# A change to a kernel

A Trainium2 kernel in raw Bass. Each change is traced through the code before it is run; then its result is given, and at the end why.

## The inputs

From the reference program:

~~~python
D_MODEL = 1024
BATCH = 1
SEQ = 256
DEPTH = 1
CHUNK = 64
N_ATTN_HEADS = 8
HEAD_DIM = 64
ATTN_WIDTH = N_ATTN_HEADS * HEAD_DIM
CONV_GROUPS = 8
CONV_WIDTH_CH = 512
CONV_K = 3
Q_BLOCK = 128
FFN_HIDDEN = int(math.ceil(8 * D_MODEL / 3 / 256) * 256)
RMS_EPS = 1e-6
_COLS = [ATTN_WIDTH, ATTN_WIDTH, ATTN_WIDTH, N_ATTN_HEADS,
         CONV_WIDTH_CH, CONV_WIDTH_CH, CONV_WIDTH_CH,
         D_MODEL, D_MODEL]
IN_COLS = sum(_COLS)
_SPLITS = list(np.cumsum(_COLS)[:-1])
MEM_LEN = 256
RET_HEADS = 4
RET_HEAD_DIM = 128
RET_WIDTH = RET_HEADS * RET_HEAD_DIM
DIFF_HEADS = 4
DIFF_HALF_DIM = 64
DIFF_V_DIM = 2 * DIFF_HALF_DIM
DIFF_WIDTH = DIFF_HEADS * DIFF_V_DIM
MIX_WIDTH = RET_WIDTH + DIFF_WIDTH
IN_COLS_2 = 4 * RET_WIDTH + 3 * DIFF_WIDTH
MEM_HEADS = 4
MEM_HEAD_DIM = D_MODEL // MEM_HEADS
D_FF = 2816
CHUNK_2 = 128
EPS = 1e-6
NEG_BIG = -1e30
_drawn_inputs = setup_inputs
def setup_inputs(seed=0):
    out = dict(first_inputs(seed))
    for name, value in second_inputs(seed + 1).items():
        if name != "x":
            out[name + "_2"] = value
    return out
def setup_inputs(seed=0):
    import zlib
    import numpy as np
    out = dict(_drawn_inputs(seed))
    spreads = {}
    factors = {'norm_ffn1_2': 8.0,
     'norm_mix_2': 4.164,
     'ret_norm_2': 8.0,
     'diff_q_norm_2': 8.0,
     'diff_k_norm_2': 8.0,
     'diff_norm_2': 64.0,
     'norm_mem_q_2': 8.0,
     'norm_mem_kv_2': 8.0,
     'mem_q_norm_2': 8.0,
     'mem_k_norm_2': 8.0,
     'norm_ffn2_2': 26.08,
     'norm_out_2': 8.384}
    for name, (base, spread) in spreads.items():
        noise = np.random.default_rng([zlib.crc32(name.encode()), seed]).standard_normal(out[name].shape)
        drawn = base * np.exp(spread * noise) if base else spread * noise
        out[name] = __import__('jax').numpy.asarray(drawn.astype(out[name].dtype))
    for name, factor in factors.items():
        out[name] = (out[name] * factor).astype(out[name].dtype)
    return out
~~~

## The kernel

This version passes the check below. Parts that the changes do not touch are left out, as marked.

~~~python
from contextlib import ExitStack
import concourse.bass as bass
from concourse import mybir
F32 = mybir.dt.float32
F32R = mybir.dt.float32r
ALU = mybir.AluOpType
ACT = mybir.ActivationFunctionType
AX = mybir.AxisListType.X
P = 128
T = 256
D = 1024
KD = D // P
# ... lines 13 to 17 left out
LAM_INIT = 0.2
# ... lines 19 to 22 left out
DQ, DK, DV, RQ, RK, RV, RG = 102, 104, 106, 108, 110, 112, 114
# ... lines 24 to 36 left out
def through_banks(chunks, first=0):
# ... lines 38 to 51 left out
S_FFN0, S_FFN1, S_MIX2, S_MEMQ, S_FFN2, S_OUT = range(6)
LAST = [OUT1 + 4, FFN[0] + FFN_CHUNKS, FFN[1] + FFN_CHUNKS, OUT2 + 4, OUTM + 4, FFN[2] + FFN_CHUNKS]
# ... lines 54 to 66 stand in the diff
            return ctx.enter_context(nc.sbuf_tensor(name, shape, dt))
        def sem(name):
            return ctx.enter_context(nc.semaphore(name))
        def shared(*parts):
            with ExitStack() as turn:
                return [turn.enter_context(nc.sbuf_tensor(name, shape, dt)) for name, shape, dt in parts]
# ... lines 73 to 75 left out
        q_hi, mem_k_lo = sb("q_hi", [P, KD, T], F32R), sb("mem_k_lo", [P, KD, T], F32R)
# ... lines 77 to 83 left out
        act_both = sb("act_both", [P, KD, 2, T], F32R)
        act_hi, act_lo = act_both[:, :, 0, :], act_both[:, :, 1, :]
        mix_hi = sb("mix_hi", [P, KD, T], F32R)
        mix_lo = sb("mix_lo", [P, KD, T], F32R)
        ffn_hi = sb("ffn_hi", [P, 2, T], F32R)
        ffn_lo = sb("ffn_lo", [P, 2, T], F32R)
        last_hi = sb("last_hi", [P, 2, T], F32R)
        last_lo = sb("last_lo", [P, 2, T], F32R)
        rs = sb("rs", [P, T])
        diag = sb("diag", [P, 2, P])
        norms = sb("norms", [P, 100])
        sq_out = sb("sq_out", [P, 512])
        h_sq = sb("h_sq", [P, 2, T])
# ... lines 97 to 111 stand in the diff
        idle = L0[:, 0, :]
        gain_rows = k_T[:, :, :].rearrange("p a b -> p (a b)")
        m_n = gate[:, 8:16, :].rearrange("p a b -> p (a b)").rearrange("p (t d) -> p t d", t=2)
        mem_nat = L1[:, :, :].rearrange("p a b -> p (a b)").rearrange("p (t d) -> p t d", t=2)
# ... lines 116 to 123 stand in the diff
        mem_blocks = v_flat.rearrange("p (k n) -> p k n", k=KD)
        k_flat = k_mem[:, :, :].rearrange("p a b -> p (a b)")
# ... lines 126 to 130 left out
        sel = table[:, 0:4, :].rearrange("p a b -> p (a b)").rearrange("p (h m) -> p h m", h=8)
        sel_r = mix_hi[:, 4:8, :].rearrange("p a b -> p (a b)").rearrange("p (h m) -> p h m", h=8)
# ... lines 133 to 140 stand in the diff
        raw_dq_both = gate[:, 8:12, :].rearrange("p a b -> p (a b)").rearrange("p (k n) -> p k n", k=8)
        k_n = [gate[:, 2 * t:2 * t + 2, :].rearrange("p a b -> p (a b)") for t in range(2)]
        rq_T, rk_T = gate[:, 8:12, :], gate[:, 12:16, :]
        rv_tok = [forget[:, 2 * t:2 * t + 2, :].rearrange("p a b -> p (a b)") for t in range(2)]
# ... lines 145 to 149 left out
        unused = [gate[:, 8:12, :], gate[:, 12:16, :]]
# ... lines 151 to 161 stand in the diff
        last_sums = norms[:, 0:3]
# ... lines 163 to 172 left out
        lam, lam_e, lam_p = small[:, 1:2], small[:, 2:4], small[:, 4:6]
        up_banks, gate_banks = (ctx.enter_context(nc.psum_tensor(n, [P, 2, 512], F32)) for n in ("up_banks", "gate_banks"))
        bank = [x[:, i, :] for x in (up_banks, gate_banks) for i in range(2)]
        bank += [ctx.enter_context(nc.psum_tensor(f"bank{i}", [P, 512], F32))[:, :] for i in range(4, 8)]
        pair = [b.rearrange("p (a t) -> p a t", a=2) for b in bank]
        quad = [b.rearrange("p (a t) -> p a t", a=4) for b in bank]
        UP, SUM, AUX, ACC = 0, 2, 3, 4
        gate_halves, up_halves = (x[:, :, :].rearrange("p m (s t) -> p m t s", s=2) for x in (gate_banks, up_banks))
        SCORES, TURN, VALUES = (ACC, ACC + 1, UP, UP + 1), (ACC + 2, SUM, SUM, UP), (ACC + 3, AUX, AUX, UP + 1)
        TURN_Q = (SUM, AUX, ACC, ACC + 1)
        MEM_TURN = (SUM, AUX, UP, UP + 1)
        DIFF_OUT, RET_OUT = (ACC + 3, SUM), (SUM, AUX)
# ... lines 185 to 188 left out
        const_landed, par_landed = sem("const_landed"), sem("par_landed")
# ... lines 190 to 205 left out
        zeroed, par_turned, par_ready = sem("zeroed"), sem("par_turned"), sem("par_ready")
        x_turned, x_done = sem("x_turned"), sem("x_done")
        act_hi_done, act_lo_done = sem("act_hi_done"), sem("act_lo_done")
        aux_done, aux_free = sem("aux_done"), sem("aux_free")
# ... lines 210 to 215 left out
        rsum_done, rmean_done, rsq_done, rd_done = sem("rsum_done"), sem("rmean_done"), sem("rsq_done"), sem("rd_done")
# ... lines 217 to 223 stand in the diff
        mixhi_done, mixlo_done = sem("mixhi_done"), sem("mixlo_done")
# ... lines 225 to 232 left out
        lam_done, lamx_done = sem("lam_done"), sem("lamx_done")
# ... lines 234 to 265 left out
        def parameter_rows(engine, r, n, src, cols=P, at=0):
            engine.dma_start(par_rows[r:r + n, at:at + cols], src).then_inc(par_landed, 16)
        def parameters(engine):
            engine.wait_ge(zeroed, 3)
# ... lines 270 to 297 left out
        def _(sp):
            def slot(c):
                return c % RING
            def free(c):
                if isinstance(c, int) and c < RING:
                    return
                sp.wait_ge(lo_done, c - RING + 1)
# ... lines 305 to 317 left out
            def norm_rows(name):
                sp.dma_start(gain_rows[:, :], a[name][0:1, :].to_broadcast([P, D])).then_inc(rows_landed, 16)
# ... lines 320 to 341 left out
            def x_part(i):
                cols = slice(256 * i, 256 * i + 256)
                sp.dma_start(x_n[:, :, cols], a["x"][0].rearrange("(t p) d -> p t d", p=P)[:, :, cols]).then_inc(x_landed[i], 16)
            def first_weights(i, at, width, done):
                cols = slice(at, at + width)
                sp.dma_start(first_rows_of(stage, i)[:, :, cols],
# ... lines 348 to 354 left out
            x_part(2)
# ... lines 356 to 362 stand in the diff
            rows(V, w_in, 0, 4, 1024, 512, slot(V))
            parameters(sp)
            rows(V + 1, w_in, 512, 4, 1024, 512, slot(V + 1))
            more_parameters(sp)
            for r in range(0, P, 32):
                sp.dma_start(sel[r:r + 32, :, :], a["consts"][0:32, C_END:C_END + 1024].rearrange("p (h m) -> p h m", h=8)
# ... lines 369 to 378 left out
            for i in range(4):
                rows(BR0 + i, a["w_branch"][0, i % 2], 0, 4, 512 * (i // 2), 512, slot(BR0 + i))
                if i == 1:
                    sp.wait_ge(y_done, 4)
                    sp.wait_ge(z_done, 2)
# ... lines 384 to 386 left out
            sp.wait_ge(pv_done, 4)
# ... lines 388 to 394 left out
            sp.wait_ge(m_gained, 4)
            norm_rows("norm_ffn_post")
            def key_blocks(j):
                if j == 0:
                    sp.wait_ge(kscaled_done, 4)
# ... lines 400 to 409 left out
            def diff_query_blocks():
                wait_read(sp, DQ + 1)
# ... lines 412 to 443 left out
        def _(pe):
            def three(dst, w, lo_w, x, lo_x, first, last, group=True):
                pe.matmul(dst, w, x, start=first, stop=False, skip_group_check=not group)
                pe.matmul(dst, w, lo_x, start=False, stop=False, skip_group_check=not group)
                return pe.matmul(dst, lo_w, x, start=False, stop=last, skip_group_check=not group)
# ... lines 449 to 470 left out
            def first_part():
# ... lines 472 to 481 left out
                for k in range(2):
                    for m in range(2):
                        pe.matmul(dst[:, m, :], wl[:, k, m * P:m * P + P], act_hi[:, k, :], start=False, stop=False,
                                  skip_group_check=True)
            def first_queries(i, j, ready, low_ready):
# ... lines 487 to 489 left out
                for k in range(2):
                    pe.wait_ge(act_lo_done, 2 * i + k + 1)
                    for m in range(2):
                        w = wh[:, k, 256 * j + m * P:256 * j + m * P + P]
                        pe.matmul(dst[:, m, :], w, act_hi[:, 2 * i + k, :], start=i == 0 and k == 0 and m == 0, stop=False,
                                  skip_group_check=True)
# ... lines 496 to 537 left out
            def up_blocks(c):
# ... lines 539 to 541 left out
                for m in range(2):
# ... lines 543 to 551 left out
                    for k in range(KD):
                        mm = pe.matmul(bank[UP + m][:, T:2 * T], wl[:, k, ms], act_hi[:, k, :], start=False, stop=k == KD - 1,
                                       skip_group_check=True)
# ... lines 555 to 586 left out
            def factor_rows(i, to):
                pe.wait_ge(diag_done, i + 1)
                for t in range(2):
                    mm = pe.matmul(bank[to][:, t * P:t * P + P], ones, diag[:, t, :], start=True, stop=True)
                mm.then_inc(rows_done, 1)
            def turn_x(n, h):
                for p in (2 * h, 2 * h + 1):
                    for t in range(2):
                        pe.wait_ge(x_done, 4 * n + 2 * h + max(t, p % 2) + 1)
                        for m in range(2):
                            d0 = (2 * p + m) * P
                            mm = pe.transpose(pair[ACC + p][:, m, t * P:t * P + P], x_n[:, t, d0:d0 + P], ident)
                    mm.then_inc(x_turned, 1)
# ... lines 600 to 606 stand in the diff
                    pe.wait_ge(lg_free, first + g - 2)
# ... lines 608 to 621 stand in the diff
                wh = w_hi[:, c % RING, :].rearrange("p (k n) -> p k n", k=2)
                wl = w_lo[:, c % RING, :].rearrange("p (k n) -> p k n", k=2)
                down_product(wh, wl, hid_hi, hid_lo, first, done, cleared, cleared_before, between)
            def down_product(wh, wl, hid_hi, hid_lo, first, done=None, cleared=None, cleared_before=0, between=None, order=range(4)):
                for q in order:
# ... lines 627 to 630 left out
                    ts, ns = slice(q % 2 * P, q % 2 * P + P), slice(512 * (q // 2), 512 * (q // 2) + 512)
# ... lines 632 to 742 left out
            for i in (2, 3):
                hi_ready, lo_ready = ((half_hi_done, 3), (half_lo_done, 3)) if i == 2 else ((hi_done, 4), (lo_done, 4))
# ... lines 745 to 751 stand in the diff
            up_tok(V, act_hi, act_lo, 0)
            pe.wait_ge(par_landed, 16 * 24)
# ... lines 754 to 790 stand in the diff
            def turn_probs(e, tile, src, maps, e0):
# ... lines 792 to 794 left out
                for i in range(4):
                    mm = pe.transpose(quad[ACC + (e - e0) % 4][:, i, :], src(maps + i), ident)
                mm.then_inc(tp_done, 1)
# ... lines 798 to 803 stand in the diff
                turn_probs(e, 1, lambda m: L1[:, m, k0:k0 + P], 4 * (e % 2), 0)
# ... lines 805 to 807 left out
            for b in range(4):
                own = [slice(64 * i, 64 * i + 64) for i in range(2)]
                vs = [slice(b * P + 64 * i, b * P + 64 * i + 64) for i in range(2)]
                for i in range(2):
                    pe.matmul(pair[ACC + b][own[i], 0, :], v_tok[:, 0, vs[i]], p_T0[:, 2 * b + i, :],
# ... lines 813 to 878 left out
            def turn_diff_keys(t):
                pe.wait_ge(kn_done, t + 1)
                aux(A_DK[t])
                for h in range(4):
                    mm = pe.transpose(quad[AUX][:, h, :], k_n[t][:, h * P:h * P + P], ident)
                mm.then_inc(aux_done, 1)
# ... lines 885 to 887 left out
            turn_diff_keys(1)
# ... lines 889 to 899 stand in the diff
            turn_probs(6, 2, lambda m: L0[:, 2 * m, :], 0, 6)
# ... lines 901 to 906 left out
            for t in range(2):
                for h in range(4):
                    hs = slice(h * P, h * P + P)
# ... lines 910 to 921 left out
            for t in range(2):
# ... lines 923 to 925 left out
                else:
                    pe.wait_ge(aux_free, A_DK[1] + 1)
# ... lines 928 to 1036 left out
        def _(act):
            copy, table_exp = ACT.Copy, ACT.Exp
# ... lines 1039 to 1049 left out
            def gained(gains, col, turned, after, blocks=range(KD)):
                for b in blocks:
# ... lines 1052 to 1054 left out
                    act.activation(act_hi[:, b, :], pair[ACC + b // 2][:, b % 2, :], copy,
                                   scale=gains[:, col + b:col + b + 1]).then_inc(act_hi_done, 1)
# ... lines 1057 to 1090 left out
            def feed_forward(f):
# ... lines 1092 to 1095 left out
                def hidden_hi(t, i, after, to):
# ... lines 1097 to 1099 left out
                    act.activation(to, h_T, copy).then_inc(ffn_hi_done, 1)
# ... lines 1101 to 1118 left out
            act.wait_ge(zeroed, 2)
# ... lines 1120 to 1126 left out
            def first_hi(i, at, width, ready, done):
                act.wait_ge(ready, 16)
                cols = slice(at, at + width)
                act.activation(first_rows_of(w_hi, i)[:, :, cols], first_rows_of(stage, i)[:, :, cols], copy).then_inc(done, 1)
# ... lines 1131 to 1145 left out
            first_gained(3)
            deviation(N_X0)
# ... lines 1148 to 1158 stand in the diff
            act.wait_ge(fz_done, 1)
            act.activation(fe, fe, table_exp).then_inc(fexp_done, 1)
            scaled_tok(V, 1, v_tok[:, 1, :], factors[N_X0])
# ... lines 1162 to 1176 stand in the diff
            exps(0, L0, P)
# ... lines 1178 to 1183 left out
            def conv_hi(b):
                act.wait_ge(y_done, b + 1)
                if b == 0:
                    act.wait_ge(aux_done, A_F + 1)
                act.activation(mix_hi[:, b, :], y_T[:, b % 2, :], copy).then_inc(mixhi_done, 1)
            def keep_probs(e, to):
                act.wait_ge(tp_done, e + 1)
                act.activation(to, quad[ACC + (e if e < 6 else e - 6) % 4], copy).then_inc(tp_free, 1)
            hi(16)
# ... lines 1193 to 1198 stand in the diff
            for e in range(2, 4):
# ... lines 1200 to 1208 left out
            act.wait_ge(lg_done, 8)
# ... lines 1210 to 1215 left out
            for b in range(4):
                act.wait_ge(pv_done, b + 1)
                act.activation(mix_hi[:, 4 + b, :], pair[ACC + b][:, 0, :], copy).then_inc(mixhi_done, 1)
# ... lines 1219 to 1233 left out
            def merged_hi(b):
                act.wait_ge(merged_turned, b // 2 + 1)
                act.activation(act_hi[:, b, :], pair[UP + b // 2 % 2][:, b % 2, :], copy).then_inc(act_hi_done, 1)
# ... lines 1237 to 1245 left out
            def key_read(p, t):
                src = token_result(act, MEMK + 2 * p, t)
# ... lines 1248 to 1253 left out
                act.activation(raw_k[:, t, 512 * p:512 * p + 512], src, copy).then_inc(up_free_act, 1)
            for b in range(KD):
# ... lines 1256 to 1261 left out
                act.activation(mix_hi[:, b, :], k_mem[:, b, :], copy,
                               scale=par[:, G_MEMKV + b:G_MEMKV + b + 1]).then_inc(mem_hi_done, 1)
# ... lines 1264 to 1316 left out
            def diff_query_in(t):
                src = token_result(act, DQ, t)
                act.activation(q_sq[t][:, :, :].rearrange("p a b -> p (a b)"), src, ACT.Square).then_inc(dqsq_done, 1)
                act.activation(raw_dq[t], src, copy).then_inc(up_free_act, 1)
            def diff_key_in(t):
                src = token_result(act, DK, t)
# ... lines 1323 to 1363 left out
            def head_sums(bank_, t, to, place, done, function, shift=None):
                for h in range(4):
                    i = slice(4 * t + h, 4 * t + h + 1)
                    bias = 0.0 if shift is None else shift[:, i]
# ... lines 1368 to 1424 left out
            def query_in(p, t):
                src = token_result(act, MEMQ + 2 * p, t)
# ... lines 1427 to 1440 left out
            def mem_exps(h):
                act.wait_ge(max_done, 4 + h + 1)
                for t in range(2):
                    i = 2 * h + t
                    e = act.activation(p_mem[:, i, :], pair[SCORES[h]][:, t, :], table_exp, bias=nmax[:, i:i + 1],
                                       scale=q_f[:, i:i + 1], accum_out=psum_[:, i:i + 1])
# ... lines 1447 to 1530 left out
        def _(dve):
            steps = [0]
            def then(ins):
                steps[0] += 1
                ins.then_inc(dve_step, 1)
                dve.wait_ge(dve_step, steps[0])
# ... lines 1537 to 1561 left out
            def spread(n):
# ... lines 1563 to 1565 left out
                for t in range(2):
                    ins = dve.tensor_scalar(diag[:, t, :], ident, factors[n][:, t:t + 1], None, ALU.mult)
                ins.then_inc(diag_done, 1)
            def residual(s, q, scale=None):
                src, x = quarter(dve, s, q), of_x(x_n, q)
                if scale is None:
                    dve.tensor_tensor(x, src, x, ALU.add).then_inc(x_done, 1)
                else:
                    dve.scalar_tensor_tensor(x, src, scale, x, ALU.mult, ALU.add).then_inc(x_done, 1)
            def after_norm(n, s, rows):
# ... lines 1576 to 1583 left out
                for q in range(4):
                    x, t = of_x(x_n, q), q % 2
                    dve.scalar_tensor_tensor(x, of_x(m_n, q), factors[n][:, t:t + 1], x, ALU.mult, ALU.add).then_inc(x_done, 1)
# ... lines 1587 to 1603 left out
            def softmax_max(tile, L, nk):
                o = 8 * (tile % 2)
                dve.wait_ge(dve_step, steps[0])
                dve.tensor_reduce(nmax[:, o:o + 8], L[:, :, 0:nk], AX, ALU.max, negate=True).then_inc(max_done, 1)
            def inverse_sums(tile):
                o = 8 * (tile % 2)
                dve.wait_ge(exp_done, tile + 1)
                then(dve.reciprocal(prec[:, o:o + 8], psum_[:, o:o + 8]))
                return o
            def read_scores(g, first):
                qt, b = g // 4, g % 4
                nk = P * (qt + 1)
                L = L1 if qt else L0
                dve.wait_ge(lg_done, first + g + 1)
# ... lines 1618 to 1623 stand in the diff
                    else:
                        ins = dve.scalar_tensor_tensor(L[:, m, :], src, diff_f[:, 8 * qt + m:8 * qt + m + 1],
                                                       alibi[:, b, T - nk:T], ALU.mult, ALU.add)
                ins.then_inc(lg_free, 1)
                dve.wait_ge(lg_free, first + g + 1)
            def gate_sum(done):
                dve.wait_ge(used, done)
                dve.tensor_reduce(g_s, gate_halves, AX, ALU.add).then_inc(gate_read, 1)
            def feed_forward(f, extra=None, then_low=None):
                base = FFN[f]
                def gate_part(t, i):
# ... lines 1635 to 1640 left out
                    dve.tensor_tensor(g_s, g_s, over(rs), ALU.mult).then_inc(gate_scaled, 1)
                def silu_part(t, i):
                    dve.wait_ge(silu_done, t + (f * PAIRS + i + 1))
                    dve.tensor_tensor(silu, silu, over(rs), ALU.mult).then_inc(silu_scaled, 1)
                def up_part(t, i, chunk, to=ffn_lo[:, :, :], of=ffn_hi[:, :, :]):
                    n = f * PAIRS + i + 1
                    dve.wait_ge(used, t * 3 + (chunk + 1))
                    dve.tensor_reduce(u_s, up_halves, AX, ALU.add).then_inc(up_read, 1)
# ... lines 1649 to 1652 left out
                    dve.tensor_tensor(to, h_T, of.bitcast(F32), ALU.subtract).then_inc(ffn_lo_done, 1)
# ... lines 1654 to 1678 left out
            dve.tensor_copy(first_gain[:, :], bank[ACC + 2][:, 0:KD]).then_inc(gain_done, 1)
            def first_lo(i, at, width, ready, done):
                dve.wait_ge(*ready)
                cols = slice(at, at + width)
                dve.tensor_tensor(first_rows_of(w_lo, i)[:, :, cols], first_rows_of(stage, i)[:, :, cols],
                                  first_rows_of(w_hi, i)[:, :, cols].bitcast(F32), ALU.subtract).then_inc(done, 1)
            def first_gained(part):
                for m in range(2):
                    b = 2 * part + m
                    dve.wait_ge(act_hi_done, b + 1)
                    dve.scalar_tensor_tensor(act_lo[:, b, :], pair[ACC + m][:, 0, :], first_gain[:, b:b + 1],
                                             act_hi[:, b, :].bitcast(F32), ALU.mult, ALU.subtract).then_inc(act_lo_done, 1)
# ... lines 1691 to 1709 left out
            lo(3)
# ... lines 1711 to 1717 stand in the diff
                dve.wait_ge(first_done, c - Q + 1)
                dve.scalar_tensor_tensor(q_T[:, b:b + 2, :], pair[FIRST_BANKS[c]], 0.125, over(rs), ALU.mult, ALU.mult
                                         ).then_inc(up_free, 1)
            def key_block(b):
# ... lines 1722 to 1725 left out
                dve.tensor_reduce(k_T[:, b, :], bank[FIRST_BANKS[(K + b // 2, b % 2)]].rearrange("p (s t) -> p t s", s=2),
                                  AX, ALU.add).then_inc(up_free, 1)
# ... lines 1728 to 1735 left out
            dve.tensor_tensor(k_T[:, :, :], k_T[:, :, :], over(rs, 4), ALU.mult)
            dve.wait_ge(par_turned, 1)
            dve.tensor_copy(par[:, :], bank[SUM][:, 0:P]).then_inc(par_ready, 1)
            dve.wait_ge(par_ready, 1)
            dve.tensor_tensor(lam_p[0:64, 0:1], par[0:64, LAMQ:LAMQ + 1], par[0:64, LAMK:LAMK + 1], ALU.mult)
            dve.tensor_tensor(lam_p[64:P, 1:2], par[64:P, LAMQ:LAMQ + 1], par[64:P, LAMK:LAMK + 1], ALU.mult
# ... lines 1742 to 1772 stand in the diff
                read_scores(g, 0)
            softmax_max(0, L0, P)
            scaled(HC + 1, hc_T[:, 1, :, :], rs, 13)
# ... lines 1776 to 1780 left out
            def normal(tile, L, nk):
# ... lines 1782 to 1796 left out
            def conv_lo(b):
                dve.wait_ge(mixhi_done, b + 1)
                dve.tensor_tensor(mix_lo[:, b, :], y_T[:, b % 2, :], mix_hi[:, b, :].bitcast(F32), ALU.subtract
# ... lines 1800 to 1803 left out
            normal(1, L1, T)
# ... lines 1805 to 1810 stand in the diff
            conv_lo(2)
# ... lines 1812 to 1815 left out
            for b in range(4):
                dve.wait_ge(mixhi_done, 4 + b + 1)
                dve.tensor_tensor(mix_lo[:, 4 + b, :], pair[ACC + b][:, 0, :], mix_hi[:, 4 + b, :].bitcast(F32),
                                  ALU.subtract).then_inc(mixlo_done, 1)
            lo(21)
            lo(22)
            def merge(j):
                cols = slice(512 * (j // 2), 512 * (j // 2) + 512)
                dve.wait_ge(gates_done, 2 * j + 2)
                for t in range(2):
# ... lines 1826 to 1830 left out
                    dve.tensor_tensor(y, bank[ACC + 2 * (j % 2) + t], y, ALU.mult).then_inc(br_free, 1)
                    if j % 2:
                        dve.wait_ge(br_free, 2 * j + t + 1)
                        dve.tensor_tensor(c, c, y, ALU.add).then_inc(merged, 1)
            def merged_lo(h):
                for b in range(4 * h, 4 * h + 4):
                    dve.wait_ge(act_hi_done, 8 + b // 2 * 2 + 2)
                    dve.tensor_tensor(act_lo[:, b, :], pair[UP + b // 2 % 2][:, b % 2, :], act_hi[:, b, :].bitcast(F32),
                                      ALU.subtract).then_inc(act_lo_done, 1)
# ... lines 1840 to 1853 left out
            for b in range(KD):
# ... lines 1855 to 1857 left out
                dve.scalar_tensor_tensor(mix_lo[:, b, :], k_mem[:, b, :], par[:, G_MEMKV + b:G_MEMKV + b + 1],
                                         mix_hi[:, b, :].bitcast(F32), ALU.mult, ALU.subtract).then_inc(mem_lo_done, 1)
# ... lines 1860 to 1923 left out
            for t in range(2):
                dve.wait_ge(dqsq_done, t + 1)
                ins = dve.tensor_reduce(diff_f[:, 8 * t:8 * t + 8], groups(q_sq[t][:, :, :].rearrange("p a b -> p (a b)")), AX, ALU.add)
# ... lines 1927 to 1954 left out
            def difference(tile, L, nk):
# ... lines 1956 to 1960 left out
                for h in range(4):
                    ins = dve.scalar_tensor_tensor(L[:, 2 * h, 0:nk], L[:, 2 * h + 1, 0:nk], prec[:, o + 2 * h + 1:o + 2 * h + 2],
# ... lines 1963 to 2004 left out
            for t in range(2):
# ... lines 2006 to 2008 left out
                for h in range(4):
                    i = 4 * t + h
                    ins = dve.tensor_scalar(ret_n[:, t, h * P:h * P + P], quad[RET_OUT[t]][:, h, :], ro_mean[:, i:i + 1],
# ... lines 2012 to 2043 left out
            def queries(h):
                dve.wait_ge(q_hi_done, h + 1)
                for i in range(2):
                    ins = dve.scalar_tensor_tensor(q_lo[h][:, i, :], pair[TURN_Q[h]][:, i, :], par[:, MQN + i:MQN + i + 1],
# ... lines 2048 to 2123 left out
            def last_part(part):
                if part:
                    dve.wait_ge(used, LAST[S_OUT])
                    dve.wait_ge(x_done, 4 * S_OUT + 4)
                    x, src = x_n[:, 1, 768:D], gate_banks[:, 0, 0:256]
                else:
                    dve.wait_ge(acc_done, 3 * S_OUT + 4)
                    x, src = x_n[:, 1, 512:D], bank[ACC + 3]
                dve.scalar_tensor_tensor(x, src, 0.5, x, ALU.mult, ALU.add).then_inc(x_done, 1)
# ... lines 2133 to 2141 left out
            def last_bias():
                dve.wait_ge(ssq_done, 4 * N_OUT + 4)
                then(dve.tensor_tensor(last_sums[:, 2:3], square_sums[N_OUT][:, 2:3], last_sums[:, 0:1], ALU.add))
                dve.tensor_scalar(last_sums[:, 2:3], last_sums[:, 2:3], 1.0 / D, EPS, ALU.mult, ALU.add).then_inc(last_bias_done, 1)
# ... lines 2146 to 2171 left out
        def _(pool):
            steps = [0]
            def then(ins):
                steps[0] += 1
                ins.then_inc(pool_step, 1)
                pool.wait_ge(pool_step, steps[0])
            then(pool.memset(ident, 1.0))
            pool.affine_select(ident, ident, [[-1, P]], ALU.is_equal, 0.0, base=0, channel_multiplier=1).then_inc(ident_ready, 1)
# ... lines 2180 to 2188 stand in the diff
                pool.tensor_tensor(zs, zs, hc_T[:, j, :, :], ALU.mult).then_inc(z_done, 1)
            pool.wait_ge(kf_done, 1)
            for h in range(4):
                wait_read(pool, MEMK + h - h % 2 + 1)
                for t in range(2):
                    k = raw_k[:, t, 256 * h:256 * h + 256]
                    ins = pool.tensor_scalar(k, k, k_f[:, 2 * h + t:2 * h + t + 1], None, ALU.mult)
                ins.then_inc(kscaled_done, 1)
# ... lines 2197 to 2201 left out
def constants():
# ... lines 2203 to 2205 left out
    tri = np.concatenate([i[:, None] <= i[None, :], np.ones((P, P))], 1)
    causal = np.where(P + q >= k, 0.0, -1e30)
    sel = (i[:, None, None] == np.arange(8)[None, :, None]) * np.ones((1, 1, P))
# ... lines 2209 to 2230 left out
~~~

## The check

Each version is built for the chip and then run in the instruction-level simulator with its race detector on. The run must end, and the outputs must be finite and agree with the reference within bounds. A version can fail by a data race, a semaphore race, a deadlock, NaN or inf, wrong values, a read of memory that it has not written, or a refusal by the build. The simulator fills memory that was never written with NaN and refuses most reads of bytes that still belong to an earlier tile.

## Change 1, to the kernel above

~~~diff
--- before.py
+++ after.py
@@ -54,13 +54,13 @@
 BY_TOKENS = [0, 2, 1, 3]
 N_X0, N_MEM, N_POST0, N_FFN0, N_POST1, N_FFN1, N_MIX2, N_MEMQ, N_FFN2, N_OUT = range(10)
 ROWS = [N_X0, N_FFN0, N_FFN1, N_MIX2, N_FFN2]
-A_F, A_LOGF, A_CUM = 0, 1, 2
-A_DK = [3, 4]
-A_BEFORE_FFN = [3, 3, 5]
+A_F = 0
+A_DK = [1, 2]
+A_BEFORE_FFN = [1, 1, 3]
 G_MIX_PRE, G_MIX_POST, G_FFN_PRE, G_FFN_POST = 0, 8, 16, 24
 G_FFN1, G_MIX2, G_MEMQ, G_MEMKV, G_FFN2 = 32, 40, 48, 56, 64
 CONV, RETN, DIFN, MQN, MKN, DQN, DKN, LAMQ, LAMK, BF = 80, 92, 93, 94, 96, 98, 99, 100, 101, 102
-C_ID, C_ONE, C_HALVES, C_TRI, C_CAUSAL, C_END = 0, 128, 256, 384, 640, 896
+C_CAUSAL, C_END = 640, 896
 def build(nc, a, out):
     with ExitStack() as ctx:
         def sb(name, shape, dt=F32):
@@ -97,15 +97,14 @@
         h_std = sb("h_std", [P, 2, T])
         k_T = sb("k_T", [P, 4, T])
         L1 = sb("L1", [P, 8, T])
-        const = sb("const", [P, C_END])
+        ident_, ones_, causal_ = sb("ident", [P, P]), sb("ones", [P, P]), sb("causal", [P, T])
         par_rows = sb("par_rows", [P, P])
         par = sb("par", [P, P])
         first_rows = sb("first_rows", [KD, P])
         first_gain = sb("first_gain", [P, KD])
         wf = sb("wf", [P, KD, 8])
         forget = sb("forget", [P, 4, T])
-        fz, fe, logf = (forget[:, i, :] for i in range(3))
-        logf_tok = sb("logf_tok", [P, 2, P])
+        fz, fe, cum, f_low = (forget[0:64, i, :] for i in range(4))
         c_tok = sb("c_tok", [P, 2, 8])
         small = sb("small", [P, 160])
         eps_t = sb("eps_t", [P, 1])
@@ -116,8 +115,7 @@
         mem_T = q_pad[:, :, :, :].rearrange("p a b t -> p (a b) t")
         p_T0 = mem_T
         p_T1 = k_T[:, :, :].rearrange("p a b -> p (a b)").rearrange("p (m q) -> p m q", m=8)
-        wf_hi = mix_hi[:, 0:4, :].rearrange("p a b -> p (a b)").rearrange("p (k n) -> p k n", k=KD)
-        wf_lo = mix_lo[:, 0:4, :].rearrange("p a b -> p (a b)").rearrange("p (k n) -> p k n", k=KD)
+        wf_both = mix_hi[:, 0:4, :].rearrange("p a b -> p (a b)").rearrange("p (k n) -> p k n", k=KD)
         v_flat = v_mem[:, :, :].rearrange("p a b -> p (a b)")
         gb_T = v_flat[:, 0:1024].rearrange("p (a t) -> p a t", a=4)
         hc_T = v_flat[:, 1024:2048].rearrange("p (j a t) -> p j a t", j=2, a=2)
@@ -133,8 +131,8 @@
         negc = mix_lo[:, 4, :]
         q_T = q_pad[:, 0, :, :]
         dq_blocks, q_by_tokens = (q_pad[:, i, :, :].rearrange("p a b -> p (a b)").rearrange("p (k n) -> p k n", k=8) for i in (1, 0))
-        wf_hi4, wf_lo4 = (w.rearrange("p k (g n) -> p k g n", g=4)[:, :, :, 0:8] for w in (wf_hi, wf_lo))
-        wf4 = wf[:, :, None, :].to_broadcast([P, KD, 4, 8])
+        wf_hi2, wf_lo2 = (wf_both.rearrange("p k (g n) -> p k g n", g=4)[:, :, g:g + 2, 0:8] for g in (0, 2))
+        wf2 = wf[:, :, None, :].to_broadcast([P, KD, 2, 8])
         alibi, decay = table[:, 0:4, :], table[:, 4:8, :]
         k_sq = [gate[:, 4 + 2 * t:6 + 2 * t, :].rearrange("p a b -> p (a b)") for t in range(2)]
         raw_dq = [gate[:, 8 + 2 * t:10 + 2 * t, :].rearrange("p a b -> p (a b)") for t in range(2)]
@@ -151,11 +149,7 @@
         p_mem = L1
         raw_q = gate[:, 8:16, :].rearrange("p a b -> p (a b)").rearrange("p (t n) -> p t n", t=2)
         q_lo = (ffn_hi, ffn_lo, last_hi, last_lo)
-        ident = const[:, C_ID:C_ID + P]
-        ones = const[:, C_ONE:C_ONE + P]
-        halves = const[:, C_HALVES:C_HALVES + P]
-        tri = const[:, C_TRI:C_TRI + T]
-        causal = const[:, C_CAUSAL:C_CAUSAL + T]
+        ident, ones, causal = ident_[:, :], ones_[:, :], causal_[:, :]
         eps = eps_t[:, :]
         raw_k = L1[:, :, :].rearrange("p a b -> p (a b)").rearrange("p (t n) -> p t n", t=2)
         square_sums = [norms[:, 4 * n:4 * n + 4] for n in range(10)]
@@ -217,7 +211,8 @@
         rn_done, rt_done, rhi_done, rlo_done = sem("rn_done"), sem("rt_done"), sem("rhi_done"), sem("rlo_done")
         wf_hi_done, wf_lo_done = sem("wf_hi_done"), sem("wf_lo_done")
         fz_done, fexp_done, fln_done = sem("fz_done"), sem("fexp_done"), sem("fln_done")
-        logf_done, negc_done = sem("logf_done"), sem("negc_done")
+        f_low_done, cum_done, cum_turned = sem("f_low_done"), sem("cum_done"), sem("cum_turned")
+        negc_done, negc_ready, sel_done = sem("negc_done"), sem("negc_ready"), sem("sel_done")
         lg_done, lg_free, max_done, exp_done = sem("lg_done"), sem("lg_free"), sem("max_done"), sem("exp_done")
         max_half = sem("max_half")
         p_done, tp_done, tp_free, pv_done = sem("p_done"), sem("tp_done"), sem("tp_free"), sem("pv_done")
@@ -356,7 +351,7 @@
             x_part(3)
             first_weights(2, 0, 512, half_landed[1])
             first_weights(2, 512, 512, landed[2])
-            sp.dma_start(const[:, P:C_END], a["consts"][:, P:C_END]).then_inc(const_landed, 16)
+            sp.dma_start(causal, a["consts"][:, C_CAUSAL:C_END]).then_inc(const_landed, 16)
             free(3)
             first_weights(3, 0, 1024, landed[0])
             sp.dma_start(wf[:, :, :], w_in.rearrange("(k p) n -> p k n", p=P)[:, :, 1536:1544]).then_inc(wf_landed, 16)
@@ -600,7 +595,28 @@
             def aux(n):
                 if n:
                     pe.wait_ge(aux_free, n)
-            def logits(g, first, bias):
+            def forget_logits():
+                pe.wait_ge(aux_free, A_F + 1)
+                pe.wait_ge(negc_ready, 1)
+                pe.wait_ge(sel_done, 1)
+                banks = [[quad[b][:, j, :] for j in range(4) for b in (SUM, AUX)],
+                         [pair[ACC + 2 * (j // 2) + i][:, j % 2, :] for j in range(4) for i in range(2)]]
+                for qt in range(2):
+                    nk = P * (qt + 1)
+                    for j in range(4):
+                        for i in range(2):
+                            own = slice(64 * i, 64 * i + 64)
+                            pe.matmul(banks[qt][2 * j + i], q_T[own, j, qt * P:qt * P + P], k_T[own, j, 0:nk],
+                                      start=j % (2 if qt else 4) == 0, stop=False, skip_group_check=True)
+                for qt in range(2):
+                    nk = P * (qt + 1)
+                    for j in range(4):
+                        for i in range(2):
+                            own = slice(64 * i, 64 * i + 64)
+                            mm = pe.matmul(banks[qt][2 * j + i], sel_r[own, 2 * j + i, :], negc[own, 0:nk],
+                                           start=False, stop=True, skip_group_check=True)
+                        mm.then_inc(lg_done, 1)
+            def logits(g, first):
                 qt, b = g // 4, g % 4
                 nk = P * (qt + 1)
                 if qt:
@@ -608,14 +624,8 @@
                 for j in (b, b + 1):
                     for i in range(2):
                         own = slice(64 * i, 64 * i + 64)
-                        q = q_T[own, j, qt * P:qt * P + P] if bias else q_by_tokens[own, 4 * qt + j, :]
-                        mm = pe.matmul(pair[ACC + b + i][:, j - b, 0:nk], q,
-                                       k_T[own, j, 0:nk], start=True, stop=not bias)
-                    if bias:
-                        for i in range(2):
-                            own = slice(64 * i, 64 * i + 64)
-                            mm = pe.matmul(pair[ACC + b + i][:, j - b, 0:nk], sel_r[own, 2 * j + i, :],
-                                           negc[own, 0:nk], start=False, stop=True)
+                        mm = pe.matmul(pair[ACC + b + i][:, j - b, 0:nk], q_by_tokens[own, 4 * qt + j, :],
+                                       k_T[own, j, 0:nk], start=True, stop=True)
                 mm.then_inc(lg_done, 2)
             def down(c, hid_hi, hid_lo, first, done=None, cleared=None, cleared_before=0, between=None):
                 pe.wait_ge(lo_done, c + 1)
@@ -745,7 +755,7 @@
                 for j in range(2):
                     first_queries(i, j, hi_ready, lo_ready)
                     if i == 3 and j == 0:
-                        pe.wait_ge(const_landed, 16)
+                        pe.wait_ge(zeroed, 7)
                         factor_rows(0, ACC)
                 for j in range(2):
                     first_keys(i, j, (hi_done, i + 1), (lo_done, i + 1))
@@ -754,37 +764,18 @@
             pe.wait_ge(up_free, FREED[(K, 1)])
             pe.transpose(bank[SUM][:, 0:P], par_rows[:, :], ident).then_inc(par_turned, 1)
             pe.wait_ge(wf_lo_done, 1)
-            aux(A_F)
             for k in range(KD):
-                mm = three(bank[AUX][:, 0:T], wf_hi[:, k, :], wf_lo[:, k, :], act_hi[:, k, :], act_lo[:, k, :],
-                           k == 0, k == KD - 1)
+                mm = pe.matmul(bank[AUX], wf_both[:, k, :], act_both[:, k, :, :].rearrange("p s t -> p (s t)"),
+                               start=k == 0, stop=k == KD - 1)
             mm.then_inc(aux_done, 1)
             up_tok(V, act_hi, act_lo, 1)
-            pe.wait_ge(par_ready, 2)
-            pe.matmul(bank[SUM][:, 0:2], ones, lam_p, start=True, stop=True).then_inc(lam_done, 1)
             up(GB, act_hi, act_lo)
             up(GB + 1, act_hi, act_lo)
-            pe.wait_ge(logf_done, 1)
-            aux(A_LOGF)
-            for t in range(2):
-                mm = pe.transpose(bank[AUX][:, t * P:t * P + P], logf[:, t * P:t * P + P], ident)
-            mm.then_inc(aux_done, 1)
             up(GC, act_hi, act_lo)
-            aux(A_CUM)
-            pe.matmul(bank[AUX][:, 0:8], tri[:, 0:P], logf_tok[:, 0, 0:8], start=True, stop=True)
-            pe.matmul(bank[AUX][:, 8:16], tri[:, P:T], logf_tok[:, 0, 0:8], start=True, stop=False)
-            pe.matmul(bank[AUX][:, 8:16], tri[:, 0:P], logf_tok[:, 1, 0:8], start=False, stop=True)
-            pe.matmul(bank[AUX][:, T:2 * T], logf_tok[:, 0, :], tri, start=True, stop=False)
-            pe.matmul(bank[AUX][:, T + P:2 * T], logf_tok[:, 1, :], tri[:, 0:P],
-                      start=False, stop=True).then_inc(aux_done, 1)
             up(GC + 1, act_hi, act_lo)
             up(HC, act_hi, act_lo)
-            pe.wait_ge(aux_free, A_CUM + 1)
-            for g in (0, 2):
-                logits(g, 0, True)
+            forget_logits()
             up(HC + 1, act_hi, act_lo)
-            for g in (4, 6):
-                logits(g, 0, True)
             up_tok(GATE_C, act_hi, act_lo, 0)
             up_tok(GATE_C, act_hi, act_lo, 1)
             up_tok(GATE_C + 2, act_hi, act_lo, 0)
@@ -798,6 +789,8 @@
             pe.wait_ge(lg_free, 8)
             for e in range(2):
                 turn_probs(e, 0, lambda m: L0[:, m, :], 4 * e, 0)
+            pe.wait_ge(par_ready, 2)
+            pe.matmul(bank[SUM][:, 0:2], ones, lam_p, start=True, stop=True).then_inc(lam_done, 1)
             up_tok(GATE_C + 2, act_hi, act_lo, 1)
             for e in range(2, 6):
                 k0 = P * ((e - 2) // 2)
@@ -889,11 +882,11 @@
             pe.wait_ge(aux_free, A_DK[0] + 1)
             pe.wait_ge(dq_turned, 2)
             for g in (0, 2):
-                logits(g, 8, False)
+                logits(g, 8)
             up(RQ, act_hi, act_lo)
             pe.wait_ge(aux_free, A_DK[1] + 1)
             for g in (4, 6):
-                logits(g, 8, False)
+                logits(g, 8)
             up(RQ + 1, act_hi, act_lo)
             up(RK, act_hi, act_lo)
             pe.wait_ge(lg_free, 16)
@@ -1148,11 +1141,13 @@
             hi(3)
             hi(4)
             act.wait_ge(wf_landed, 16)
-            act.wait_ge(zeroed, 6)
-            act.activation(wf_hi4, wf4, copy).then_inc(wf_hi_done, 1)
+            act.wait_ge(zeroed, 5)
+            act.activation(wf_hi2, wf2, copy).then_inc(wf_hi_done, 1)
             rows_out(N_X0, ACC)
             hi(5)
             hi(6)
+            act.wait_ge(aux_done, A_F + 1)
+            act.activation(f_low, bank[AUX][64:P, 0:T], copy).then_inc(f_low_done, 1)
             hi(7)
             act.wait_ge(r_done, N_X0 + 1)
             scaled_tok(V, 0, v_tok[:, 0, :], factors[N_X0])
@@ -1162,15 +1157,13 @@
             act.wait_ge(fexp_done, 1)
             act.activation(fe, fe, ACT.Ln, bias=1.0).then_inc(fln_done, 1)
             hi(8)
-            act.wait_ge(lam_done, 1)
-            act.activation(lam_e, bank[SUM][:, 0:2], table_exp).then_inc(lamx_done, 1)
+            act.wait_ge(cum_done, 1)
+            act.activation(negc[0:64], cum, copy, scale=-1.0).then_inc(negc_done, 1)
             act.wait_ge(table_landed, 64)
-            act.activation(sel_r, sel, copy)
+            act.activation(sel_r, sel, copy).then_inc(sel_done, 1)
             hi(9)
             hi(10)
             hi(11)
-            act.wait_ge(aux_done, A_CUM + 1)
-            act.activation(negc, bank[AUX][:, T:2 * T], copy, scale=-1.0).then_inc(negc_done, 1)
             hi(12)
             hi(13)
             hi(14)
@@ -1193,6 +1186,8 @@
             conv_hi(0)
             for e in range(2):
                 keep_probs(e, p_T0[:, 4 * e:4 * e + 4, 0:P])
+            act.wait_ge(lam_done, 1)
+            act.activation(lam_e, bank[SUM][:, 0:2], table_exp).then_inc(lamx_done, 1)
             hi(17)
             gate_in(GATE_C, 1, 0)
             gate_in(GATE_C, 1, 1)
@@ -1618,6 +1613,8 @@
                 for i in range(2):
                     m = 2 * b + i
                     src = pair[ACC + b - b % 2 + i][:, b % 2, 0:nk]
+                    if first == 0 and qt == 0:
+                        src = quad[(SUM, AUX)[i]][:, b, :]
                     if first == 0:
                         ins = dve.scalar_tensor_tensor(L[:, m, :], src, c_tok[:, qt, m:m + 1],
                                                        causal[:, T - nk:T], ALU.add, ALU.add)
@@ -1711,7 +1708,7 @@
             lo(4)
             dve.wait_ge(zeroed, 6)
             dve.wait_ge(wf_hi_done, 1)
-            dve.tensor_tensor(wf_lo4, wf4, wf_hi4.bitcast(F32), ALU.subtract).then_inc(wf_lo_done, 1)
+            dve.tensor_tensor(wf_lo2, wf2, wf_hi2.bitcast(F32), ALU.subtract).then_inc(wf_lo_done, 1)
             dve.wait_ge(rs_done, 1)
             def query(c):
                 b = 2 * (c - Q)
@@ -1742,31 +1739,31 @@
                               ).then_inc(par_ready, 1)
             lo(6)
             dve.wait_ge(aux_done, A_F + 1)
-            dve.tensor_tensor(fz, bank[AUX][:, 0:T], rs[:, :], ALU.mult).then_inc(aux_free, 1)
+            dve.wait_ge(f_low_done, 1)
+            then(dve.tensor_tensor(fz, bank[AUX][0:64, 0:T], f_low, ALU.add))
+            dve.tensor_tensor(fz, bank[AUX][0:64, T:2 * T], fz, ALU.add).then_inc(aux_free, 1)
             dve.wait_ge(aux_free, A_F + 1)
-            then(dve.tensor_scalar(fz, fz, par[:, BF:BF + 1], None, ALU.add))
+            then(dve.tensor_tensor(fz, fz, rs[0:64, :], ALU.mult))
+            then(dve.tensor_scalar(fz, fz, par[0:64, BF:BF + 1], None, ALU.add))
             dve.scalar_tensor_tensor(fe, fz, -1.0, fz, ALU.mult, ALU.min).then_inc(fz_done, 1)
+            then(dve.tensor_scalar(f_low, fz, 0.0, None, ALU.min))
             lo(7)
             dve.wait_ge(fln_done, 1)
-            dve.scalar_tensor_tensor(logf, fz, 0.0, fe, ALU.min, ALU.subtract).then_inc(logf_done, 1)
+            then(dve.tensor_tensor_scan(cum, f_low, fe, 0.0, ALU.add, ALU.subtract))
+            turned = dve.transpose(fz[0:32, :], cum[0:32, :])
+            turned.then_inc(cum_done, 1)
             scaled(GB, gb_T[:, 0:2, :], rs, 8)
+            dve.wait_ge(cum_done, 1)
+            for g in range(4):
+                dve.tensor_copy(c_tok[32 * g:32 * g + 32, :, :],
+                                fz[0:32, :].rearrange("p (t g n) -> p t g n", t=2, g=4)[:, :, g, 0:8])
+            dve.wait_ge(negc_done, 1)
+            then(dve.scalar_tensor_tensor(negc[32:64], cum[32:64], -1.0, negc[32:64].bitcast(F32), ALU.mult, ALU.subtract))
+            dve.tensor_copy(negc[64:P], negc[0:64].bitcast(F32)).then_inc(negc_ready, 1)
             scaled(GB + 1, gb_T[:, 2:4, :], rs, 9)
-            dve.wait_ge(lamx_done, 1)
-            then(dve.tensor_tensor(lam, lam_e[:, 1:2], lam_e[:, 0:1], ALU.subtract))
-            then(dve.tensor_scalar(lam, lam, -LAM_INIT, None, ALU.add))
             then(dve.tensor_scalar(par[:, DIFN:DIFN + 1], par[:, DIFN:DIFN + 1], 1.0 - LAM_INIT, None, ALU.mult))
             then(dve.tensor_tensor(par[:, DKN:DKN + 1], par[:, DKN:DKN + 1], par[:, DQN:DQN + 1], ALU.mult))
-            dve.wait_ge(aux_done, A_LOGF + 1)
-            dve.tensor_copy(logf_tok[:, :, :].rearrange("p t q -> p (t q)"), bank[AUX][:, 0:2 * P]).then_inc(aux_free, 1)
             scaled(GC, z_T[:, 0:2, 2:T + 2], rs, 10)
-            dve.wait_ge(aux_done, A_CUM + 1)
-            dve.wait_ge(negc_done, 1)
-            dve.tensor_copy(c_tok[:, :, :].rearrange("p a b -> p (a b)"), bank[AUX][:, 0:16])
-            for r in (slice(32, 64), slice(96, P)):
-                ins = dve.scalar_tensor_tensor(negc[r], bank[AUX][r, T:2 * T], -1.0, negc[r].bitcast(F32),
-                                               ALU.mult, ALU.subtract)
-            ins.then_inc(aux_free, 1)
-            dve.wait_ge(aux_free, A_CUM + 1)
             scaled(GC + 1, z_T[:, 2:4, 2:T + 2], rs, 11)
             scaled(HC, hc_T[:, 0, :, :], rs, 12)
             for g in range(4):
@@ -1805,6 +1802,9 @@
             conv_lo(0)
             conv(1)
             lo(17)
+            dve.wait_ge(lamx_done, 1)
+            then(dve.tensor_tensor(lam, lam_e[:, 1:2], lam_e[:, 0:1], ALU.subtract))
+            then(dve.tensor_scalar(lam, lam, -LAM_INIT, None, ALU.add))
             conv_lo(1)
             conv(2)
             lo(18)
@@ -2180,9 +2180,9 @@
             pool.memset(small[:, :], 0.0).then_inc(zeroed, 1)
             pool.memset(eps_t[:, :], EPS).then_inc(zeroed, 1)
             pool.memset(par_rows[:, :], 0.0).then_inc(zeroed, 1)
-            pool.memset(wf_hi.bitcast(F32), 0.0).then_inc(zeroed, 1)
-            pool.memset(wf_lo.bitcast(F32), 0.0).then_inc(zeroed, 1)
+            pool.memset(wf_both.bitcast(F32), 0.0).then_inc(zeroed, 2)
             pool.memset(z_T[:, :, 0:2], 0.0).then_inc(zeroed, 1)
+            pool.memset(ones, 1.0).then_inc(zeroed, 1)
             for j in range(2):
                 wait_scaled(pool, HC + j)
                 zs = z_T[:, 2 * j:2 * j + 2, 2:T + 2]
~~~

### Trace

1. The diff in order.
 - Constants: A_F=0, A_DK=[1,2], A_BEFORE_FFN=[1,1,3]; most C_ names go.
 - `const` is split into `ident`, `ones` and `causal`; `forget` is cut to 64 rows, with `cum` and `f_low`; `logf_tok` goes.
 - `wf_hi`/`wf_lo` merge into `wf_both` (groups 0-1 high, 2-3 low).
 - Semaphores f_low_done, cum_done, cum_turned, negc_ready and sel_done are added.
 - SP loads only `causal`.
 - PE: `forget_logits` uses SUM, AUX and ACC..ACC+3, `logits` loses its bias, and factor_rows waits `zeroed` 7 instead of `const_landed`. The forget product is one matmul per k; the two AUX stages go; the lam product moves after the first turn_probs.
 - ACT: new f_low, negc and sel_done steps; lam_e moves.
 - DVE: new src for qt 0, a scan, a transpose, c_tok copies, negc rows; lam moves.
 - Pool: `wf_both` memset adds 2, and a `ones` memset is added.

2. Do the `zeroed` counts still match? small 1, eps 2, par_rows 3, `wf_both` +2 gives 5, z_T 6, ones 7. `parameters` waits 3, ACT waits 5 before writing `wf_hi2`, DVE waits 6, and PE waits 7 before reading `ones`. Each wait covers its buffer.

3. Is the forget product right? The stationary columns are 4 groups of 32, so PSUM rows 0-63 hold the high weights and 64-127 the low. The moving operand is 512 columns, high then low activations, exactly one bank. High*high is rows 0:64, columns 0:T; high*low is rows 0:64, T:2T; low*high is rows 64:P, 0:T. ACT copies the last to `f_low`; DVE waits `f_low_done` before touching AUX, then adds the other two. Three terms, and ACT and DVE do not meet in the bank.

4. Is the cumulative sum right? `fe` becomes ln(1+exp(-|z|)). `f_low` becomes min(z,0), and the `then` closes that write before the scan. The scan gives (f_low + state) - fe, the running sum of log-sigmoid. The 32x32 block transpose gives fz[p, 32b+n] = cum[n, 32b+p]. For t=1, g=2 the copy takes columns 192..199 into c_tok rows 64..95, tokens 192..223. This agrees.

5. negc: ACT writes rows 0:64 after `cum_done`. DVE makes rows 32:64 the remainder after `negc_done`, and `then` precedes the copy into 64:P. Inputs `cum[32:64]` and `negc[32:64]` start in one quadrant. PE waits `negc_ready` and `sel_done`. Both halves are written before use.

6. aux counts: `aux_free` gets 1 from the forget read, then the two key turns. A_DK=[1,2] and the 3 for the last entry fit. The lam product writes SUM after `pe.wait_ge(lg_free, 8)`, so the score reads of SUM are over. ACT takes lam_e after `lam_done`, and DVE takes lam after `lamx_done`, which ACT reaches before hi(17) while DVE has only needed hi(17) for lo(17). No cycle is seen there.

7. Accumulation flags in `forget_logits`. For qt 0, index 2j+i is quad[(SUM, AUX)[i]][:, j, :]. start is true at j=0 only, once in SUM and once in AUX; j=1..3 find clear bits and overwrite. For qt 1, start is true at j=0 and j=2, once per ACC bank. The biases then add. Row tiles i=0 and i=1 always go to different banks. The sums are right, and DVE's src expressions name the same places.

8. Who holds a score bank while DVE reads it? The second pass has `mm.then_inc(lg_done, 1)` after every j. After j=0 of qt 0, lg_done is 1, and PE goes on at once to the bias matmuls of j=1, into quad[SUM][:, 1, :] and quad[AUX][:, 1, :], then j=2 and j=3. DVE's read_scores(0, 0) has `dve.wait_ge(lg_done, first + g + 1)`, a wait for 1, and then reads quad[SUM][:, 0, :] and quad[AUX][:, 0, :].

9. Does anything hold either side? PE has no wait inside `forget_logits` after its three opening ones. DVE comes from scaled(HC), whose product precedes `forget_logits` on PE, so DVE can be standing at the wait. At value 1, DVE reads SUM while PE writes SUM columns 128..255 on the same partitions; values 2 and 3 repeat this. The Trainium skill's PSUM page says that TensorE writing and VectorE reading one bank and quadrant together raise a collision, even at disjoint columns, and asks for guarding by bank. The earlier `logits` added 2 only after both j of its two banks were complete, so it had no such window.

10. For qt 1: j=0 raises lg_done to 5, and DVE's g=4 reads pair[ACC][:, 0] and pair[ACC+1][:, 0] while PE writes column half 1 of both for j=1. The same conflict is open if DVE has caught up; nothing orders it.

11. Who orders the `causal` load? The removed `pe.wait_ge(const_landed, 16)` used to reach DVE through lg_done. The diff adds no other wait on `const_landed`, and read_scores has none before `causal[:, T - nk:T]`. A wait in left-out DVE lines cannot be excluded, so this is a second, less certain unordered pair: a DMA write against a DVE read.

12. Weighing: the arithmetic, flags and counts hold, and no deadlock shows. The bank overlap at lg_done 1 follows wholly from printed lines, and on no schedule is it ordered. The `causal` load is a further possible race of the same class. The forecast is a data race, most likely reported as a bank conflict between a bias matmul and DVE's score read in SUM or AUX.

Verdict before the run: it fails with a data race (chance of passing: 12 in 100).

### Result

The version failed with a data race.

~~~text
PsumBankConflict: PSUM bank conflict (core 0): DVE READ(gate_banks) and the earlier PE WRITE(gate_banks) both use PSUM bank 2, partitions 0-31, and nothing orders them: the earlier instruction is PE instruction #426 and engine DVE is only synchronized with PE instructions through #421.
Prior Instruction I-961 :  PE Matmult out=[dt.float32@gate_banks_set+384:[[1024, 128], [1, 128]]] in=[dt.float32r@mix_lo_set+1024:[[2048, 64], [1, 128]], dt.float32r@mix_hi_set+1792:[[2048, 64], [1, 128]]] start_tensor_calc=False stop_tensor_calc=True tile_size=(64, 128) tile_position=(0, 0) 
Current Instruction I-5283 : DVE TensorScalarPtr wait:S[lg_done]>=1 out=[dt.float32@L0_set:[[1024, 128], [1, 128]]] in=[dt.float32@gate_banks_set:[[1024, 128], [1, 128]], dt.float32@c_tok_set:[[16, 128], [1, 1]], dt.float32@causal_set+128:[[256, 128], [1, 128]]] op0=AluOpType.add reverse0=False op1=AluOpType.add reverse1=False apply_transpose=False is_tensor_scalar_addr=False is_scalar_tensor_tensor=True is_tensor_tensor_scan=False negate_second_output=False 
~~~

## Trying a fix

Step 8 found it: DVE's `lg_done` >= 1 covers PE through #421, while #426, the j=3 bias matmul at +384, writes bank 2, SUM. The count must follow the last write to each bank, in both qt. For step 11's possible "unordered `causal` load", add a `const_landed` wait.

~~~diff
--- before.py
+++ after.py
@@ -616,5 +616,6 @@
                             mm = pe.matmul(banks[qt][2 * j + i], sel_r[own, 2 * j + i, :], negc[own, 0:nk],
                                            start=False, stop=True, skip_group_check=True)
-                        mm.then_inc(lg_done, 1)
+                        if j == 3 or (qt and j == 1):
+                            mm.then_inc(lg_done, 2 if qt else 4)
             def logits(g, first):
                 qt, b = g // 4, g % 4
@@ -1767,4 +1768,5 @@
             scaled(GC + 1, z_T[:, 2:4, 2:T + 2], rs, 11)
             scaled(HC, hc_T[:, 0, :, :], rs, 12)
+            dve.wait_ge(const_landed, 16)
             for g in range(4):
                 read_scores(g, 0)
~~~

`lg_done` now steps to 4, 6 and 8, each time after the last matmul into the banks it releases, so every score read follows all PE writes to its bank. The total stays 8 and PE waits for nothing between the steps, so no deadlock arises. The `causal` load is one DMA adding 16. The remaining risk is a fault in the moved lam steps or in bank reuse that the first conflict hid. Chance of passing: 80 in 100.

The patched version passed the check.

The pass confirms the regrouped increments; the patched version was not run on a chip. They cure the bank fault of qt 0 and give up only the overlap of DVE's first score reads with the remaining qt 0 bias matmuls. The words "in both qt" ask for more than the fault needed: DVE's qt 1 score reads come after `scaled(HC + 1, hc_T[:, 1, :, :], rs, 13)`, whose product PE issues after all of `forget_logits`. The body of `scaled` is left out, but it has to wait for that product. The "unordered `causal` load" named above is a guess at left-out DVE lines, as step 11 itself allowed. So the need for `dve.wait_ge(const_landed, 16)` is not proven.

## Why change 1 failed

The rule is in the Trainium skill's PSUM page: order engines by bank and quadrant, not by address, so disjoint columns do not make a TensorE write and a VectorE read of one bank safe. Before the change, the single `mm.then_inc(lg_done, 2)` in `logits` followed every matmul of its bank pair. A chip would be harmed if the two accesses overlap in time.

The trace in hindsight. The forecast was right. Steps 8 and 9 decided it, and step 12's statement that the pair is ordered on no schedule holds. Step 10 is false in saying that nothing orders the qt 1 pair. It looked only at `lg_done` and missed that DVE passes `scaled(HC + 1, ...)` before its qt 1 score reads, while PE runs `up(HC + 1, act_hi, act_lo)` after `forget_logits()`. That wait orders the qt 1 reads after every bias matmul. Step 11's doubt over `causal` rested on left-out lines: the failing run did not name that load, and the patched version passed with a wait added for it. Step 1 misstates one line: `forget` keeps its shape `[P, 4, T]`, and only the views `fz, fe, cum, f_low` are cut to rows 0:64. Nothing in the forecast rested on it.

To carry over. When score groups are repacked so that several share a PSUM bank, check that another engine's read of one group is ordered against every matmul into the same bank and quadrants, not only against the matmuls of that group. The order may come from the releasing semaphore or from another wait that the reader passes first.
